# A change to a kernel

A Trainium2 kernel in raw Bass. Each change is traced through the code before it is run; then its result is given, and at the end why.

## The inputs

From the reference program:

~~~python
D_MODEL = 1024
BATCH = 1
SEQ = 512
DEPTH = 2
N_EVEN = (DEPTH + 1) // 2
N_ODD = DEPTH // 2
HG_HEADS = 4
HG_DK = 128
HG_DV = 128
HG_WIDTH = HG_HEADS * HG_DK
HG_CHUNK = 32
CV_CH = D_MODEL - HG_HEADS * HG_DV
CV_K = 31
IN_COLS = 4 * HG_WIDTH + 2 * CV_CH
POOL_WINDOWS = (2, 4, 8, 16)
POOL_GROUPS = len(POOL_WINDOWS)
POOL_CH = D_MODEL // POOL_GROUPS
MEM_LEN = 256
XA_HEADS = 4
XA_DH = D_MODEL // XA_HEADS
D_FF = -(-(8 * D_MODEL) // (3 * 256)) * 256
ALPHA = (2 * DEPTH) ** 0.25
BETA = (8 * DEPTH) ** -0.25
LN_EPS = 1e-5
RMS_EPS = 1e-6
N_A_LAYERS = DEPTH // 2
N_B_LAYERS = DEPTH - N_A_LAYERS
GLA_HEADS = 4
GLA_KEY_DIM = D_MODEL // 2
GLA_VAL_DIM = D_MODEL
GLA_HK = GLA_KEY_DIM // GLA_HEADS
GLA_HV = GLA_VAL_DIM // GLA_HEADS
GLA_GATE_RANK = 16
GLA_GATE_NORM = 16.0
GLA_CHUNK = 64
A_PROJ = 2 * GLA_KEY_DIM + 2 * GLA_VAL_DIM + GLA_GATE_RANK
SWA_HEAD_DIM = 64
SWA_Q_HEADS = D_MODEL // SWA_HEAD_DIM
SWA_GROUP = 8
SWA_KV_HEADS = SWA_Q_HEADS // SWA_GROUP
def setup_inputs(seed=0):
    out = dict(first_inputs(seed))
    for name, value in second_inputs(seed + 1).items():
        if name != "x":
            out[name + "_2"] = value
    return out
def setup_inputs(seed=0):
    import zlib
    import numpy as np
    out = dict(_drawn_inputs(seed))
    spreads = {}
    factors = {'lb_param': 4.502,
     'mem_ln_g': 8.0,
     'mem_ln_b': 3.469,
     'hg_norm_g': 8.0,
     'cv_b': 5.804,
     'cv_ln_g': 8.0,
     'cv_ln_b': 8.0,
     'pool_scale': 6.3,
     'a_onorm_2': 4.872,
     'kv_norm_2': 8.0,
     'b_sinks_2': 35.172,
     'ln_mlp_2': 3.784,
     'ln_final_2': 7.449}
    for name, (base, spread) in spreads.items():
        noise = np.random.default_rng([zlib.crc32(name.encode()), seed]).standard_normal(out[name].shape)
        drawn = base * np.exp(spread * noise) if base else spread * noise
        out[name] = __import__('jax').numpy.asarray(drawn.astype(out[name].dtype))
    for name, factor in factors.items():
        out[name] = (out[name] * factor).astype(out[name].dtype)
    return out
~~~

## The kernel

This version passes the check below. Parts that the changes do not touch are left out, as marked.

~~~python
import math
from contextlib import ExitStack
import numpy as np
import concourse.bass as bass
from concourse import mybir
F32 = mybir.dt.float32
F32R = mybir.dt.float32r
U32 = mybir.dt.uint32
ACT = mybir.ActivationFunctionType
ALU = mybir.AluOpType
AX = mybir.AxisListType
D, T, P = 1024, 512, 128
KT = D // P
TT = T // P
# ... lines 15 to 31 left out
UNITS = {}
N_UNITS = 0
for _name, _n in STAGES:
    UNITS[_name] = N_UNITS
    N_UNITS += _n
PARAMS = [("mem_g", 8), ("mem_b", 8), ("lb", 12), ("hg_g", 4), ("cv_b", 4), ("cv_g", 4), ("cv_lb", 4),
# ... lines 38 to 41 left out
          ("b_gk", 4), ("onorm", 2), ("kvn", 8), ("mix2_g0", 8), ("mix2_g1", 8), ("mlp2_g0", 8),
          ("mlp2_g1", 8), ("fin_g", 8)]
COL = {}
N_PARAMS = 0
# ... lines 46 to 52 stand in the diff
for _name, _n in CONSTS:
    CCOL[_name] = N_CONSTS
    N_CONSTS += _n
def rel_buckets():
    n = np.arange(128)
    large = 16 + (np.log(np.maximum(n, 1) / 16) / np.log(128 / 16) * 16).astype(np.int32)
    return np.where(n < 16, n, np.minimum(large, 31)).astype(np.int32)
def constants():
    c = np.zeros((128, N_CONSTS), np.float32)
    def put(name, a):
# ... lines 63 to 69 stand in the diff
    put("scan32", np.broadcast_to((t % 32 != 0).astype(np.float32), (128, 512)))
    put("scan64", np.broadcast_to((t % 64 != 0).astype(np.float32), (128, 512)))
    i, j = np.arange(128)[:, None], np.arange(BAND)[None, :]
    inside = [(i <= j) & (j < i + width) for width in POOL_W]
    put("window", np.concatenate(
        [near / np.float32(width) - (i == j) for near, width in zip(inside, POOL_W)]
        + [near / np.minimum(j + 1, width).astype(np.float32) - (i == j) for near, width in zip(inside, POOL_W)], axis=1))
    hot = np.zeros((33, 384), np.float32)
# ... lines 78 to 84 left out
def plan_banks():
    used, full = [0] * 8, [0] * 8
    def fill(key, bank, unit=None):
        FILL[key] = (bank, used[bank], 0, unit, full[bank] + 1, 0)
        used[bank] += 1
        full[bank] += unit is None
# ... lines 91 to 94 left out
        for key, b, unit in fills:
# ... lines 96 to 112 left out
    def norm(name, has_mean=True):
# ... lines 114 to 170 left out
        if it in SWA_QUERIES and it % 2 == 0:
# ... lines 172 to 191 left out
        for f in ups(name, "first", c, gated):
# ... lines 193 to 246 left out
    pairs("gq", 2), pairs("gk", 2), pairs("gg", 4), token_pair("gv", 0, TT), token_pair("gv", 1, TT)
    gla()
    pairs("go", 4)
# ... lines 250 to 261 stand in the diff
    for it in range(SWA_ITEMS + 2):
        swa(it)
    fill(("so", 0, 1), 1, UNITS["so"])
    for j in range(1, 4):
        pair("so", j)
# ... lines 267 to 271 left out
SUMMED = 2
# ... lines 273 to 288 left out
    def wait(self, n=None):
# ... lines 290 to 304 left out
SIGNALS = [
    "first_hi", "first_lo",
    "x_hi",
    "tile_ready",
# ... lines 309 to 326 left out
    "gate_ready",
    "scaled",
    "kpad_ready",
# ... lines 330 to 336 stand in the diff
        def new_sem(name):
            return ctx.enter_context(nc.semaphore(name))
        sem = {n: new_sem(n) for n in SIGNALS}
        first_half_loaded = new_sem("first_half_loaded")
        raw_loaded = [new_sem(f"raw_loaded{s}") for s in range(2)]
        x_loaded = [new_sem(f"x_loaded{s}") for s in range(4)]
        mem_loaded, prm_loaded, ident_loaded = new_sem("mem_loaded"), new_sem("prm_loaded"), new_sem("ident_loaded")
# ... lines 344 to 351 stand in the diff
        act_steps, dve_steps, out_stored = new_sem("act_steps"), new_sem("dve_steps"), new_sem("out_stored")
        ones_ready = new_sem("ones_ready")
        prm = sb(ctx, "prm", [P, N_PARAMS])
        ident = sb(ctx, "ident", [P, P])
        ones = sb(ctx, "ones", [P, P])
        skb = sb(ctx, "skb", [P, 16])
        tab = sb(ctx, "tab", [33, 16])
        rtok = sb(ctx, "rtok", [P, TT])
        lbs = sb(ctx, "lbs", [P, 3, 4])
        lbm = sb(ctx, "lbm", [P, 4])
        lb0 = sb(ctx, "lb0", [P, 4])
        lb1 = sb(ctx, "lb1", [P, 4])
        rmax = sb(ctx, "rmax", [P, 2, TT])
        rsum = sb(ctx, "rsum", [P, 2, TT])
# ... lines 366 to 372 stand in the diff
        w_hi = sb(ctx, "w_hi", [P, 2, UNIT], F32R)
        w_lo = sb(ctx, "w_lo", [P, 2, UNIT], F32R)
        xs = sb(ctx, "xs", [P, KT, T])
        xh = sb(ctx, "xh", [P, KT, T], F32R)
# ... lines 377 to 379 left out
        xl = sb(ctx, "xl", [P, KT, T], F32R)
        sum_x = sb(ctx, "sum_x", [P, T])
        sum_q = sb(ctx, "sum_q", [P, T])
        sq = sb(ctx, "sq", [P, 2, T])
        mean = sb(ctx, "mean", [P, T])
        rstd = sb(ctx, "rstd", [P, T])
        first = ExitStack()
# ... lines 387 to 404 left out
        keys, values = [mk, mk1], [mv, mv1]
# ... lines 406 to 440 left out
        scan64 = sb(gla_mem, "scan64", [P, T])
# ... lines 442 to 446 left out
        sf = sb(swa_mem, "sf", [P, KT * T])
        bias = sb(swa_mem, "bias", [P, 16, 2 * P])
        kk = sb(swa_mem, "kk", [P, 2, T])
        vt = sb(swa_mem, "vt", [P, TT * P])
        y_mem = ExitStack()
        yh = sb(y_mem, "yh", [P, KT, T], F32R)
        yl = sb(y_mem, "yl", [P, KT, T], F32R)
# ... lines 454 to 457 left out
        def bank(key):
            return banks[FILL[key][0]]
        def wait_full(eng, key, i=None):
            b, _, _, unit, n, per = FILL[key]
            if unit is None:
                eng.wait_ge(bank_full[b], at(i, per, n))
            else:
                eng.wait_ge(unit_used, at(i, per, unit + 1))
        def wait_free(eng, key, i=None):
            b, n, per = FILL[key][:3]
            if n:
                eng.wait_ge(bank_free[b], at(i, per, n))
        def wait_drained(eng, key, i=None):
            b, n, per = FILL[key][:3]
            eng.wait_ge(bank_free[b], at(i, per, n + 1))
        def free(ins, key):
            ins.then_inc(bank_free[FILL[key][0]], 1)
        def col(name, k=0):
            c = COL[name] + k
            return prm[:, c:c + 1]
        LN_TAIL = {"mixn0": "mix", "mixn1": "mix", "xan0": "xa", "xan1": "xa", "ffnn0": "ffn", "ffnn1": "ffn"}
        def pair_keys(stage, n=4):
            return [(stage, j, m) for j in range(n) for m in range(2)]
# ... lines 481 to 486 left out
        def _(sp):
            def load(s, n):
                sp.dma_start(w_raw[:, s, :], w[n, :, :]).then_inc(raw_loaded[s], 16)
            sp.dma_start(xs[:, 0:2, :], x[:, 0:2, :]).then_inc(x_loaded[0], 16)
            half = UNIT // 2
            sp.dma_start(w_raw[:, 0, 0:half], w[0, :, 0:half]).then_inc(first_half_loaded, 16)
            sp.dma_start(xs[:, 2:4, :], x[:, 2:4, :]).then_inc(x_loaded[1], 16)
            sp.dma_start(w_raw[:, 0, half:], w[0, :, half:]).then_inc(raw_loaded[0], 16)
            for c in range(2, 4):
                sp.dma_start(xs[:, 2 * c:2 * c + 2, :], x[:, 2 * c:2 * c + 2, :]).then_inc(x_loaded[c], 16)
# ... lines 497 to 502 left out
            for k in range(KT):
                sp.wait_ge(sem["out_ready"], k + 1)
                sp.dma_start(out[:, k, :], xs[:, k, :]).then_inc(out_stored, 16)
            sp.wait_ge(out_stored, 16 * KT)
        @block.gpsimd
        def _(pool):
            def const(dst, name, signal, rows=P):
                c = CCOL[name]
                pool.dma_start(dst, consts[0:rows, c:c + dict(CONSTS)[name]]).then_inc(signal, 16)
# ... lines 512 to 525 left out
            const(window[:, :, :, :].rearrange("p a g t -> p (a g t)"), "window", window_loaded)
# ... lines 527 to 529 left out
            pool.wait_ge(ones_ready, 4)
            pool.dma_start(wgk[112:128, :], w_gk2).then_inc(wgk_loaded, 16)
            const(gmask[:, :], "mask64", gmask_loaded)
# ... lines 533 to 544 stand in the diff
            def mm(dst, a, b, start, stop):
                return pe.matmul(dst, a, b, start=start, stop=stop)
            def mm3(dst, a, b, start, stop):
                mm(dst, a[0], b[0], start, False)
                mm(dst, a[0], b[1], False, False)
                return mm(dst, a[1], b[0], False, stop)
            def full(ins, key):
                b, _, _, unit, _, _ = FILL[key]
                ins.then_inc(bank_full[b] if unit is None else unit_used, 1)
            def weights(c, lo, n):
                return w_hi[:, c % 2, lo:lo + n], w_lo[:, c % 2, lo:lo + n]
            def tile_ready(k):
# ... lines 557 to 562 stand in the diff
                    pe.wait_ge(w_lo_ready, c + 1)
                for m in range(2):
                    wait_free(pe, (stage, j, m))
                for k in range(KT):
                    if ready:
                        ready(k)
                    for m in range(2):
                        last = mm3(bank((stage, j, m))[:, 0:n], weights(c, k * 256 + m * P, P), src(k), k == 0, k == KT - 1)
                        if k == KT - 1:
                            full(last, (stage, j, m))
# ... lines 573 to 587 left out
            def layer_norm_sums(name, x_at, wait_tile, tiles=KT, all_tiles=False):
# ... lines 589 to 611 left out
            def xs_at(k):
                return xs[:, k, :]
            def residual_norm(name, keys_, all_tiles=False):
                layer_norm_sums(name, xs_at, lambda k: wait_drained(pe, keys_[k]), all_tiles=all_tiles)
            def rms_norm_sums(name):
                key = (name, "sq")
                seen.next("sq_used", KT - SUMMED - 1)
                wait_free(pe, key)
                mm(bank(key)[:, :], ones[:, :], sum_q[:, :], True, False)
                squares_of_last(key)
# ... lines 622 to 730 left out
            def cross_attention(l):
                name = f"xa{l}"
                def step(h):
# ... lines 734 to 759 left out
                    if 1 <= h <= HEADS:
                        g = h - 1
                        seen.next("p_ready")
                        for mt in range(MT):
                            key = (name, "pT", g, mt)
                            wait_free(pe, key)
                            for t in range(TT):
                                last = pe.transpose(bank(key)[:, t * P:(t + 1) * P],
                                                    pr[:, g % 2, t, mt * P:(mt + 1) * P], ident[:, :])
                            full(last, key)
                return step
# ... lines 771 to 776 stand in the diff
                        pe.wait_ge(w_lo_ready, at(i, per, c + 1))
                        for m in range(2):
                            wait_free(pe, (name, tag, which, m), i)
                        for k in range(KT):
# ... lines 781 to 787 stand in the diff
                        ready = None
                        c += 1
                def down(tag, c, chunk, i=None):
                    pe.wait_ge(w_lo_ready, at(i, per, c + 1))
                    pe.wait_ge(sem["h_ready"], at(i, 4, 2 * (base + chunk) + 2))
                    for m in range(KT):
                        key = (name, tag, "d", m)
                        wait_free(pe, key, i)
                        for k in range(2):
                            last = mm3(bank(key)[:, :], weights(c, k * D + m * P, P),
# ... lines 798 to 955 left out
            for j in range(4):
                feature_unit("go", j, ready=tile_ready if j == 0 else None)
            pe.wait_ge(onehot_loaded, 16)
            pe.wait_ge(table_loaded, 16)
            wait_free(pe, ("vec", 0))
            full(mm(bank(("vec", 0))[0:16, 0:384], tab[:, :], kk[0:33, 0, 0:384], True, True), ("vec", 0))
            def tile_and_sums(name):
                def ready(k):
                    tile_ready(k)
                    if k == 2:
# ... lines 966 to 991 stand in the diff
                if it == 0:
                    wait_drained(pe, ("sk", 0, 1))
                if it == 2:
                    wait_drained(pe, ("svT", 0))
                if it < SWA_ITEMS:
                    hp, nn = it // 2, it % 2
                    if nn == 0:
                        wait_drained(pe, ("sq", hp // 2, hp % 2))
# ... lines 1000 to 1002 left out
                    for n in range(2):
                        blk = 2 * nn + n
                        lo = max(blk - 1, 0) * P
                        wd = (blk + 1) * P - lo
                        for j in range(2):
                            r = slice(64 * j, 64 * j + 64)
                            last = mm(bank(keys_[j])[:, (n + 1) * 256 - wd:(n + 1) * 256], qv[r, hp, blk * P:(blk + 1) * P],
                                      kk[r, hp // 4, lo:lo + wd], True, True)
# ... lines 1011 to 1017 stand in the diff
                    key = ("swa", "o", hp)
                    if nn == 0:
                        wait_free(pe, key)
# ... lines 1021 to 1032 left out
                    if nn == 1:
                        full(last, key)
                if 1 <= it <= SWA_ITEMS:
                    g = it - 1
                    nn = g % 2
                    for j in range(2):
                        key = ("swa", "pT", g, j)
                        seen.next("p_ready")
                        wait_free(pe, key)
                        pv = mh[:, g % 2, j, :]
                        for s_ in range(1 if nn == 0 else 0, 4):
# ... lines 1044 to 1050 stand in the diff
                    pe.wait_ge(w_lo_ready, c + 1)
                    wait_free(pe, (stage, j, m))
                for k in tiles:
                    if ready:
                        ready(k)
                    last = mm3(bank((stage, j, m))[:, :], weights(c, k * 256 + m * P, P), src(k), k == 0, k == KT - 1)
                    if k == KT - 1:
                        full(last, (stage, j, m))
# ... lines 1059 to 1065 stand in the diff
                a = slice(t * P, (t + 1) * P)
                last = pe.transpose(bank(("svT", 0))[:, a], vf[:, a], ident[:, :])
# ... lines 1068 to 1078 stand in the diff
        def _(act):
            seen = Seen(act, sem)
            steps = Tally(act, act_steps)
            def give(ins, name):
                ins.then_inc(sem[name], 1)
            def split_hi(c, i=None, per=0):
                if c >= N_UNITS:
                    return
                act.wait_ge(raw_loaded[c % 2], at(i, 8 * per, 16 * (c // 2 + 1)))
                if c >= 2:
                    act.wait_ge(unit_used, at(i, per, c - 1))
                act.activation(w_hi[:, c % 2, :], w_raw[:, c % 2, :], ACT.Copy).then_inc(w_hi_ready, 1)
            def drain(key, dst, src, func=ACT.Copy, i=None, **kw):
                wait_full(act, key, i)
                free(act.activation(dst, src, func, **kw), key)
            def drain_pair(stage, j, dst, n=T, func=ACT.Copy, **kw):
                for m in range(2):
                    drain((stage, j, m), dst(m), bank((stage, j, m))[:, 0:n], func, **kw)
            def high(k, src, scale=None, dst=None):
                kw = {} if scale is None else {"scale": scale}
                give(act.activation((xh if dst is None else dst)[:, k, :], src, ACT.Copy, **kw), "x_hi")
            def square(k, src):
                if k == 2 or k >= 4:
                    seen.next("sq_used")
                give(act.activation(sq[:, k % 2, :], src, ACT.Square), "sq_ready")
# ... lines 1104 to 1116 left out
            def rms_stats(name):
                wait_drained(act, (name, "sq"))
                inverse_root(rstd[:, :], "rstd_ready")
            def apply_norm(param, l, then, n, stage=None, between=None):
                def copy_out(j):
# ... lines 1122 to 1124 left out
                    else:
                        f = 512 * "ab".index(stage[3])
                        for t in range(MT * j):
                            drain((stage, 0, t), mv1[:, t * D + f:t * D + f + T], bank((stage, 0, t))[:, :])
                for k in range(KT):
# ... lines 1130 to 1138 left out
                    give(act.activation(xs[:, k, :], xs[:, k, :], ACT.Identity, scale=col(f"{param}_g{l}", k),
                                        bias=col(f"{param}_b{l}", k)), "xn_ready")
# ... lines 1141 to 1149 left out
            def high_of_xs(k):
                own_xn()
                high(k, xs[:, k, :])
            def residual(keys, c0, n_units, norm, n=D, first=0, gain=None):
                for j in range(n_units):
                    if j >= first:
                        split_hi(c0 + j + 1)
# ... lines 1157 to 1173 stand in the diff
                k_ = 2 if gate else 1
                per = 2 * (k_ + 1)
                trips = LOOP_TRIPS[gate]
                def up(tag, c, chunk, i=None):
                    if not (gate and tag == "first"):
                        split_hi(c + 1, i, per)
                    if gate:
                        for m in range(2):
                            key = (name, tag, "g", m)
                            drain(key, sil[:, m, :], bank(key)[:, :], ACT.Silu, i)
                        split_hi(c + 2, i, per)
                    for m in range(2):
                        if gate:
                            wait_drained(act, (name, tag, "u", m), i)
                            src = hid[:, m, :]
                        else:
                            act.wait_ge(sem["hf_ready"], at(i, 4, 2 * (base - 2 * FFN_CHUNKS + chunk) + m + 1))
                            src = hid[:, chunk % 2, m, :]
# ... lines 1192 to 1202 left out
                if not gate:
                    up("late", c, 2 * trips + 1)
                    down(c + k_)
                    c += k_ + 1
# ... lines 1207 to 1213 stand in the diff
                        seen.next("b_ready", HEADS)
                    if h:
                        seen.next("kq_ready")
                        wait_full(act, (name, "kend", h - 1))
                    give(act.activation(eb[:, :], b_[:, h, :], ACT.Exp, scale=scale), "eb_ready")
                    give(act.activation(kend[:, :], b_[:, h, :], ACT.Exp, scale=-scale), "eb_ready")
                def unit(j):
                    if filler:
# ... lines 1222 to 1226 left out
                        else:
                            for t in range(MT * (jj % 2)):
                                f = t * D + jj // 2 * T
                                drain((stage, jj // 2, t), mv[:, f:f + T], bank((stage, jj // 2, t))[:, :])
# ... lines 1231 to 1240 left out
                for h in range(HEADS):
# ... lines 1242 to 1258 left out
                    for d in range(dv):
                        drain((name, "o", h, d), out_tile(h, d), bank((name, "o", h, d))[:, :])
# ... lines 1261 to 1281 left out
            def cross_attention(l):
                name = f"xa{l}"
                def step(h):
                    if h >= 2:
                        key = (name, "pT", h - 2, 0)
                        drain(key, pT[:, h % 2, 0, :], bank(key)[:, :])
                    if h < HEADS:
                        seen.next("rowmax_ready")
                        for t in range(TT):
                            key = (name, "s", h, t // 2)
                            last = act.activation(pr[:, h % 2, t, :], bank(key)[:, (t % 2) * MEM:(t % 2 + 1) * MEM], ACT.Exp,
                                                  bias=rmax[:, h % 2, t:t + 1], accum_out=rsum[:, h % 2, t:t + 1])
# ... lines 1294 to 1352 left out
            def values_out():
                for t in range(TT):
                    drain(("v", 0, t), hv[:, t, :], bank(("v", 0, t))[:, :])
# ... lines 1356 to 1370 left out
            for l in range(2):
# ... lines 1372 to 1375 left out
                queries_ahead(lambda j: j and split_hi(UNITS[f"xq{l}"] + j + 1),
                              lambda j: drain_pair(f"xq{l}", j, lambda m: qf[:, 2 * j + m, :], scale=0.0625),
# ... lines 1378 to 1385 left out
                if l == 0:
                    n = UNITS[FILLER["ffnn0"]] + 2
                    seen.skip("tile_ready", POOL_TILES)
                    def values_out(g):
                        for half in range(2):
                            key = ("pool", "z", g, half)
                            drain(key, zt[:, g, 2 * half:2 * half + 2, :],
                                  bank(key)[:, :].rearrange("p (t n) -> p t n", t=2))
                    def scaled(k):
                        seen.next("tile_ready")
# ... lines 1396 to 1454 left out
            def gated_values_out(p):
                for t in range(TT):
                    key = ("gv", p, t)
                    drain(key, gv[:, t, p * T:(p + 1) * T], bank(key)[:, :], scale=rtok[:, t:t + 1])
            split_hi(UNITS["gv"] + 1)
            split_hi(UNITS["gv"] + 2)
            gated_values_out(0)
            split_hi(UNITS["gv"] + 3)
            split_hi(UNITS["gv"] + 4)
            linear_attention("gla", 64, gb, geb, genb, kend_gla, 1.0 / 16.0, 2, lambda h, d: mh[:, h % 2, d, :], None,
                             lambda: gated_values_out(1))
# ... lines 1466 to 1486 stand in the diff
                    lo = P if it % 2 == 0 else 0
                    for j in range(2):
                        key = ("swa", "pT", it - 2, j)
                        drain(key, spT[:, it % 2, j, lo:T], bank(key)[:, lo:T])
                if it < SWA_ITEMS:
                    hp, nn = it // 2, it % 2
                    for j in range(2):
                        wait_drained(act, ("swa", "s", it, j))
                        for n in range(2):
                            lo = P if 2 * nn + n == 0 else 0
                            s_ = mh[:, it % 2, j, n * 256 + lo:(n + 1) * 256]
                            act.activation(s_, s_, ACT.Exp, scale=-1.0, bias=rmax[:, it % 2, 2 * j + n:2 * j + n + 1],
                                           accum_out=rsum[:, it % 2, 2 * j + n:2 * j + n + 1])
                        h = 2 * hp + j
                        give(act.activation(rsnk[:, it % 2, 2 * j:2 * j + 2], rmax[:, it % 2, 2 * j:2 * j + 2], ACT.Exp,
                                            bias=skb[:, h:h + 1]), "e_ready")
                if it in SWA_QUERIES and it % 4 == 0:
                    split_hi(UNITS["sq"] + 2 + it // 4)
                if it == SWA_ITEMS:
                    split_hi(UNITS["so"] + 1)
                if it >= 2 and it % 2:
# ... lines 1508 to 1515 stand in the diff
            residual(pair_keys("so"), UNITS["so"], 4, None, first=1, gain="mlp2_g1")
            rms_stats("r3")
            chunks("mlp1")
            rms_stats("fin")
        @block.vector
        def _(dve):
# ... lines 1522 to 1524 left out
            def give(ins, name):
                ins.then_inc(sem[name], 1)
                made[name] = made.get(name, 0) + 1
            def own(name):
                dve.wait_ge(sem[name], made[name])
            def split_lo(c, i=None, per=0):
                if c >= N_UNITS:
                    return
                dve.wait_ge(w_hi_ready, at(i, per, c + 1))
                dve.tensor_tensor(w_lo[:, c % 2, :], w_raw[:, c % 2, :], w_hi[:, c % 2, :].bitcast(F32), ALU.subtract)\
                   .then_inc(w_lo_ready, 1)
            def rest(k, src, gain=None, hi=None, lo=None):
                h, l = (xh if hi is None else hi)[:, k, :].bitcast(F32), (xl if lo is None else lo)[:, k, :]
                seen.next("x_hi")
                if gain is None:
                    return dve.tensor_tensor(l, src, h, ALU.subtract)
                return dve.scalar_tensor_tensor(l, src, gain, h, ALU.mult, ALU.subtract)
            def add_to_sums(k, has_mean, x_at, tiles=KT):
                if k == 0 or k >= tiles - SUMMED:
                    return
                seen.next("sq_ready", 2 if k == 1 else 1)
                if has_mean:
                    if k > 1:
                        dve.wait_ge(dve_steps, sum_step[0])
                    sum_step[0] = steps.step(dve.tensor_tensor(sum_x[:, :], x_at(0) if k == 1 else sum_x[:, :], x_at(k), ALU.add))
                if k > 1:
                    own("sq_used")
                give(dve.tensor_tensor(sum_q[:, :], sq[:, 0, :] if k == 1 else sum_q[:, :], sq[:, k % 2, :], ALU.add), "sq_used")
                if k == tiles - SUMMED - 1:
                    seen.skip("sq_ready", SUMMED)
# ... lines 1555 to 1561 stand in the diff
                    for m in range(2):
# ... lines 1563 to 1568 stand in the diff
                    if 1 <= j and k <= last:
                        wait_drained(dve, keys[j])
                        add_to_sums(j, has_mean, xs_at)
            def add(k, key, alpha=None, i=None):
                wait_full(dve, key, i)
                if alpha is None:
                    free(dve.tensor_tensor(xs[:, k, :], xs[:, k, :], bank(key)[:, :], ALU.add), key)
                else:
                    free(dve.scalar_tensor_tensor(xs[:, k, :], xs[:, k, :], alpha, bank(key)[:, :], ALU.mult, ALU.add), key)
# ... lines 1578 to 1588 left out
            def normalise(name, n, x_at, tiles, then, unit=None, stage=None, split_behind=None, split_ahead=None):
# ... lines 1590 to 1600 left out
                for k in range(tiles):
# ... lines 1602 to 1611 left out
                    if k == split_behind:
                        split_lo(unit + 1)
                then(tiles - 1)
                if unit is not None and split_behind is None:
                    split_lo(unit + 3 if stage else unit + 1)
            def rest_of_xs(k):
                seen.skip("xn_ready", 1)
                give(rest(k, xs[:, k, :]), "tile_ready")
            def scale_residual():
                for k in range(KT):
# ... lines 1622 to 1630 stand in the diff
                k_ = 2 if gate else 1
                per = 2 * (k_ + 1)
                trips = LOOP_TRIPS[gate]
                def up(tag, c, chunk, i=None):
                    if not (gate and tag == "first"):
                        split_lo(c + 1, i, per)
                    if gate:
                        split_lo(c + 2, i, per)
                        if tag == "first":
# ... lines 1640 to 1648 left out
                    if not gate:
                        for m in range(2):
                            h = hid[:, chunk % 2, m, :]
                            wait_drained(dve, (name, tag, "u", m), i)
                            dve.scalar_tensor_tensor(h, h, 0.0, h, ALU.max, ALU.mult).then_inc(sem["hf_ready"], 1)
# ... lines 1654 to 1671 left out
                if not gate:
                    up("late", c, 2 * trips + 1)
                    down("late", c + k_)
                    c += k_ + 1
# ... lines 1676 to 1683 stand in the diff
                    for m in range(2):
                        ct = 2 * pair + m
                        a, u = cacc[:, ct, :], cu[:, m, j:j + T]
                        wj = col("cv_w", ct * TAPS + j)
                        if j == 0:
                            ins = dve.tensor_scalar(a, u, wj, col("cv_b", ct), ALU.mult, ALU.add)
                        else:
                            dve.wait_ge(dve_steps, done[m])
                            ins = dve.scalar_tensor_tensor(a, u, wj, a, ALU.mult, ALU.add)
# ... lines 1693 to 1702 left out
            def linear_attention(name, chunk, q, k, b_, eb, kend, mask, states, dv, out_tile, gate_at, gain_at, filler, after_first=None, before_last=None):
# ... lines 1704 to 1721 left out
                def state_steps(h, t):
# ... lines 1723 to 1726 left out
                    for c in range(n):
                        i = t * cpt + c
                        src = bank(key)[:, c * w_:(c + 1) * w_]
# ... lines 1730 to 1734 left out
                        else:
                            ins = dve.scalar_tensor_tensor(to, states[:, (i % slots) * w_:(i % slots + 1) * w_],
# ... lines 1737 to 1752 left out
                        give(rest(dv * h + d, out_tile(h, d)), "tile_ready")
# ... lines 1754 to 1832 left out
                give(rest(k, xs[:, k, :]), "tile_ready")
            for half, ready in ((slice(0, UNIT // 2), "first_lo"), (slice(UNIT // 2, UNIT), None)):
# ... lines 1835 to 1838 left out
                dve.tensor_tensor(w_lo[:, 0, half], w_raw[:, 0, half], w_hi[:, 0, half].bitcast(F32), ALU.subtract)\
                   .then_inc(sem[ready] if ready else w_lo_ready, 1)
                if ready:
                    for k in range(2, 4):
                        give(rest(k, xs[:, k, :]), "tile_ready")
            for k in range(4, KT):
                give(rest(k, xs[:, k, :]), "tile_ready")
# ... lines 1846 to 1875 left out
            conv["it"] = conv_taps(0)
# ... lines 1877 to 1899 left out
            conv["it"] = conv_taps(1)
# ... lines 1901 to 1932 left out
            for l in range(2):
# ... lines 1934 to 1943 left out
                if l == 0:
                    normalise("ffnn0", D, xs_at, KT, rest_of_xs, UNITS[FILLER["ffnn0"]], FILLER["ffnn0"], split_ahead=3)
                    keys = [("pool", 0, m) for m in range(KT)]
                    for k in range(KT):
                        seen.next("scaled")
                        wait_full(dve, keys[k])
# ... lines 1950 to 1989 left out
            for j in range(4):
                split_lo(UNITS["gg"] + j + 1)
                for m in range(2):
                    key = ("gg", j, m)
                    wait_full(dve, key)
                    free(dve.tensor_tensor(gg[:, 2 * j + m, :], bank(key)[:, :], rstd[:, :], ALU.mult), key)
            dve.memset(sum_x[:, :], 0.0)
            dve.wait_ge(gmask_loaded, 16)
            give(dve.memset(kend_gla, 0.0), "kpad_ready")
            for j in range(4):
                split_lo(UNITS["gv"] + j + 1)
# ... lines 2001 to 2021 stand in the diff
                wait_full(dve, key)
                free(dve.tensor_tensor(kk[:, m, :], bank(key)[:, :], rstd[:, :], ALU.mult), key)
            split_lo(UNITS["sv"] + 1)
            key = ("sv", 0, 0)
# ... lines 2026 to 2032 stand in the diff
                free(dve.scalar_tensor_tensor(qv[:, 2 * j + m, :], bank(key)[:, :], -0.125, rstd[:, :], ALU.mult, ALU.mult), key)
# ... lines 2034 to 2041 stand in the diff
                    for j in range(2):
                        seen.next("e_ready")
                        d_ = rinv[:, g % 2, 2 * j:2 * j + 2]
# ... lines 2045 to 2048 left out
                        for n in range(2):
                            lo = P if g % 2 == 0 and n == 0 else 0
# ... lines 2051 to 2053 left out
                if it < SWA_ITEMS:
                    hp, nn = it // 2, it % 2
                    for j in range(2):
                        key, h = ("swa", "s", it, j), 2 * hp + j
                        wait_full(dve, key)
                        for n in range(2):
                            lo = P if 2 * nn + n == 0 else 0
                            a = slice(n * 256 + lo, (n + 1) * 256)
                            last = dve.tensor_tensor_reduce(mh[:, it % 2, j, a], bank(key)[:, a], bias[:, h, lo:], 1.0, nskb[:, h:h + 1],
                                                            ALU.add, ALU.min, rmax[:, it % 2, 2 * j + n:2 * j + n + 1])
                        free(last, key)
                if it in SWA_QUERIES and it % 2:
                    scaled_queries(1 + it // 4, it // 2 % 2)
                if it in SWA_QUERIES and it % 4 == 1:
                    split_lo(UNITS["sq"] + 2 + it // 4)
                if it == SWA_ITEMS + 1:
                    split_lo(UNITS["so"] + 1)
# ... lines 2071 to 2084 stand in the diff
            mean_square(("fin", "sq"), D)
            seen.next("rstd_ready")
            for k in range(KT):
                give(dve.scalar_tensor_tensor(xs[:, k, :], xs[:, k, :], col("fin_g", k), rstd[:, :], ALU.mult, ALU.mult), "out_ready")
# ... lines 2089 to 2133 left out
    return np.concatenate([out[name] for name, _ in STAGES])
# ... lines 2135 to 2143 left out
    return np.concatenate([v[name].reshape(n, P) for name, n in PARAMS]).T
# ... lines 2145 to 2162 left out
        args.append(nc.dram_tensor(name, a.shape, mybir.dt.from_np(a.dtype), kind="ExternalInput").ap())
# ... lines 2164 to 2168 left out
~~~

## The check

Each version is built for the chip and then run in the instruction-level simulator with its race detector on. The run must end, and the outputs must be finite and agree with the reference within bounds. A version can fail by a data race, a semaphore race, a deadlock, NaN or inf, wrong values, a read of memory that it has not written, or a refusal by the build. The simulator fills memory that was never written with NaN and refuses most reads of bytes that still belong to an earlier tile.

## Change 1, to the kernel above

~~~diff
--- before.py
+++ after.py
@@ -46,7 +46,7 @@
 for _name, _n in PARAMS:
     COL[_name] = N_PARAMS
     N_PARAMS += _n
-CONSTS = [("ident", 128), ("flip", 128), ("mask32", 128), ("mask64", 128), ("scan32", 512), ("scan64", 512),
+CONSTS = [("ident", 128), ("mask32", 128), ("mask64", 128), ("scan32", 512), ("scan64", 512),
           ("window", 2 * 4 * 144), ("onehot", 384)]
 CCOL = {}
 N_CONSTS = 0
@@ -63,7 +63,6 @@
         c[:a.shape[0], CCOL[name]:CCOL[name] + a.shape[1]] = a
     i, j = np.arange(128)[:, None], np.arange(128)[None, :]
     put("ident", (i == j).astype(np.float32))
-    put("flip", (i + j == 127).astype(np.float32))
     put("mask32", ((i <= j) & (i // 32 == j // 32)).astype(np.float32))
     put("mask64", ((i <= j) & (i // 64 == j // 64)).astype(np.float32))
     t = np.arange(512)
@@ -250,12 +249,8 @@
     fill(("vec", 0), 4)
     norm("r1", False)
     chunks("mlp0", False)
-    for m in range(2):
-        fill(("bias", m), 4 + m % 2)
     norm("r2", False)
     pairs("sk", 1)
-    for m in range(2, 8):
-        fill(("bias", m), 4 + m % 2)
     fill(("sv", 0, 0), 2 * (UNITS["sv"] % 2), UNITS["sv"])
     pair("sq", 0)
     fill(("svT", 0), 6)
@@ -330,7 +325,7 @@
     "out_ready",
 ]
 def build(nc, x, mem, params, consts, table, w_gk2, sinks, w, out):
-    scratch = nc.dram_tensor("rel_scratch", [16, 384], F32, kind="Internal").ap()
+    scratch = nc.dram_tensor("rel_scratch", [16, P, 384], F32, kind="Internal").ap()
     with ExitStack() as ctx:
         def sb(stack, name, shape, dt=F32):
             return stack.enter_context(nc.sbuf_tensor(name, shape, dt))
@@ -344,8 +339,7 @@
         scan32_loaded, hmask_loaded = new_sem("scan32_loaded"), new_sem("hmask_loaded")
         window_loaded, sinks_loaded, table_loaded = new_sem("window_loaded"), new_sem("sinks_loaded"), new_sem("table_loaded")
         wgk_loaded, scan64_loaded, gmask_loaded = new_sem("wgk_loaded"), new_sem("scan64_loaded"), new_sem("gmask_loaded")
-        onehot_loaded, vec_stored, hankel_loaded = new_sem("onehot_loaded"), new_sem("vec_stored"), new_sem("hankel_loaded")
-        flip_loaded = new_sem("flip_loaded")
+        onehot_loaded, vec_stored, bias_loaded = new_sem("onehot_loaded"), new_sem("vec_stored"), new_sem("bias_loaded")
         w_hi_ready, w_lo_ready, unit_used = new_sem("w_hi_ready"), new_sem("w_lo_ready"), new_sem("unit_used")
         bank_full = [new_sem(f"bank_full{b}") for b in range(8)]
         bank_free = [new_sem(f"bank_free{b}") for b in range(8)]
@@ -366,7 +360,7 @@
         rsnk = sb(ctx, "rsnk", [P, 2, TT])
         rinv = sb(ctx, "rinv", [P, 2, TT])
         hdec = sb(ctx, "hdec", [P, 2, 16])
-        hmask = gmask = flip = sb(ctx, "mask", [P, P])
+        hmask = gmask = sb(ctx, "mask", [P, P])
         nskb = sb(ctx, "nskb", [P, 16])
         sb(ctx, "row_pad", [P, 120])
         w_raw = sb(ctx, "w_raw", [P, 2, UNIT])
@@ -533,12 +527,11 @@
             const(scan64[:, :], "scan64", scan64_loaded)
             pool.wait_ge(unit_used, UNITS["mlp0"])
             const(kk[0:33, 0, 0:384], "onehot", onehot_loaded, 33)
-            const(flip[:, :], "flip", flip_loaded)
             wait_drained(pool, ("vec", 0))
-            pool.dma_start(scratch, vt[0:16, 0:384]).then_inc(vec_stored, 16)
+            pool.dma_start(scratch, vt[0:16, 0:384].unsqueeze(1).broadcast_to([16, P, 384])).then_inc(vec_stored, 16)
             pool.wait_ge(vec_stored, 16)
-            hankel = bass.AP(tensor=scratch.tensor, offset=0, ap=[[1, P], [384, 16], [1, 2 * P]])
-            pool.dma_start(sf[:, :].rearrange("p (h k) -> p h k", h=16), hankel).then_inc(hankel_loaded, 16)
+            shifted = bass.AP(tensor=scratch.tensor, offset=127, ap=[[383, P], [P * 384, 16], [1, 2 * P]])
+            pool.dma_start(bias[:, :, :], shifted).then_inc(bias_loaded, 16)
         @block.tensor
         def _(pe):
             seen = Seen(pe, sem)
@@ -557,6 +550,8 @@
                 seen.next("tile_ready")
             def xtile(k):
                 return xh[:, k, :], xl[:, k, :]
+            def ytile(k):
+                return yh[:, k, :], yl[:, k, :]
             def feature_unit(stage, j, src=xtile, n=T, ready=None):
                 c = UNITS[stage] + j
                 if c:
@@ -771,6 +766,7 @@
             def chunks(name, ready):
                 U, base, gate = UNITS[name], chunk_base[name], gated[name]
                 hh, hl = (fhh, fhl) if gate else (mhh, mhl)
+                src = xtile if gate else ytile
                 k_ = 2 if gate else 1
                 def up(tag, c, i=None, ready=None):
                     for which in ("g", "u") if gate else ("u",):
@@ -781,7 +777,7 @@
                             if ready:
                                 ready(k)
                             for m in range(2):
-                                last = mm3(bank((name, tag, which, m))[:, :], weights(c, k * 256 + m * P, P), xtile(k),
+                                last = mm3(bank((name, tag, which, m))[:, :], weights(c, k * 256 + m * P, P), src(k),
                                            k == 0, k == KT - 1)
                                 if k == KT - 1:
                                     full(last, (name, tag, which, m))
@@ -966,26 +962,13 @@
                         rms_norm_sums(name)
                 return ready
             chunks("mlp0", tile_and_sums("r1"))
-            pe.wait_ge(hankel_loaded, 16)
-            pe.wait_ge(flip_loaded, 16)
-            def bias_tile(m):
-                wait_free(pe, ("bias", m))
-                full(mm(bank(("bias", m))[:, :], flip[:, :], sf[:, m * T:(m + 1) * T], True, True), ("bias", m))
-            def kv_ready(k):
-                tile_ready(k)
-                if k == 3:
-                    rms_norm_sums("r2")
-            bias_tile(0)
-            bias_tile(1)
-            ytile = lambda k: (yh[:, k, :], yl[:, k, :])
-            feature_unit("sk", 0, ytile, ready=kv_ready)
-            for m in range(2, 8):
-                bias_tile(m)
+            feature_unit("sk", 0, ready=tile_ready)
+            rms_norm_sums("r2")
             c = UNITS["sv"]
             pe.wait_ge(w_lo_ready, c + 1)
             wait_free(pe, ("sv", 0, 0))
             for k in range(KT):
-                last = mm3(bank(("sv", 0, 0))[:, :], weights(c, k * P, P), ytile(k), k == 0, k == KT - 1)
+                last = mm3(bank(("sv", 0, 0))[:, :], weights(c, k * P, P), xtile(k), k == 0, k == KT - 1)
             full(last, ("sv", 0, 0))
             qv = sf[:, :].rearrange("p (k t) -> p k t", k=KT)
             def swa(it):
@@ -1011,7 +994,7 @@
                             if n == 1:
                                 full(last, keys_[j])
                 if it in SWA_QUERIES:
-                    half_unit("sq", 1 + it // 4, it // 2 % 2, range(4 * (it % 2), 4 * (it % 2) + 4), xtile)
+                    half_unit("sq", 1 + it // 4, it // 2 % 2, range(4 * (it % 2), 4 * (it % 2) + 4), ytile)
                 if it >= 2:
                     g = it - 2
                     hp, nn = g // 2, g % 2
@@ -1044,7 +1027,7 @@
                             last = pe.transpose(bank(key)[:, s_ * P:(s_ + 1) * P], pv[:, s_ * P:(s_ + 1) * P], ident[:, :])
                         full(last, key)
                 if it in SO_TILES:
-                    half_unit("so", 0, 0, SO_TILES[it], ytile, head_ready)
+                    half_unit("so", 0, 0, SO_TILES[it], xtile, head_ready)
             def half_unit(stage, j, m, tiles, src, ready=None):
                 c = UNITS[stage] + j
                 if tiles[0] == 0:
@@ -1059,7 +1042,7 @@
             def head_ready(k):
                 wait_drained(pe, ("swa", "o", k))
             SO_TILES = {SO_FIRST: range(0, 4), SO_FIRST + 2: range(4, 5), SO_FIRST + 3: range(5, 6), SO_FIRST + 4: range(6, 7)}
-            feature_unit("sq", 0, ready=tile_ready)
+            feature_unit("sq", 0, ytile, ready=tile_ready)
             wait_drained(pe, ("sv", 0, 0))
             wait_free(pe, ("svT", 0))
             for t in range(TT):
@@ -1068,11 +1051,11 @@
             full(last, ("svT", 0))
             for it in range(SWA_ITEMS + 2):
                 swa(it)
-            half_unit("so", 0, 1, range(0, 7), ytile)
-            half_unit("so", 0, 0, range(7, 8), ytile, head_ready)
-            half_unit("so", 0, 1, range(7, 8), ytile)
+            half_unit("so", 0, 1, range(0, 7), xtile)
+            half_unit("so", 0, 0, range(7, 8), xtile, head_ready)
+            half_unit("so", 0, 1, range(7, 8), xtile)
             for j in range(1, 4):
-                feature_unit("so", j, ytile)
+                feature_unit("so", j)
             chunks("mlp1", tile_and_sums("r3"))
             rms_norm_sums("fin")
         @block.scalar
@@ -1157,17 +1140,11 @@
                     for m in range(2):
                         k = 2 * j + m
                         wait_drained(act, keys[k])
-                        if k == KT - 1 and gain:
-                            late_high(gain, keys[k], range(1))
+                        if gain:
+                            high(k, xs[:, k, :], col(gain, k), yh)
                         square(k, xs[:, k, :])
-                if gain:
-                    late_high(gain, keys[KT - 1], range(1, KT))
                 if norm:
                     mean_stats(norm, n, split=behind(norm))
-            def late_high(gain, last_key, tiles=range(KT)):
-                wait_full(act, last_key)
-                for k in tiles:
-                    high(k, xs[:, k, :], col(gain, k))
             def chunks(name, final_squares=True):
                 U, base, gate = UNITS[name], chunk_base[name], gated[name]
                 hid, hh = (fh, fhh) if gate else (mh, mhh)
@@ -1207,7 +1184,10 @@
                 down(c)
                 for k in range(KT):
                     wait_drained(act, (name, "last", "d", k))
-                    square(k, xs[:, k, :])
+                    if name == "mlp0":
+                        high(k, xs[:, k, :], col("kvn", k))
+                    else:
+                        square(k, xs[:, k, :])
             def linear_attention(name, chunk, b_, eb, kend, kpad, scale, dv, out_tile, filler, last_values, before_last=None):
                 def prepare(h):
                     if h == 0:
@@ -1466,21 +1446,12 @@
             residual(pair_keys("go"), UNITS["go"], 4, None, gain="mlp2_g0")
             rms_stats("r1")
             chunks("mlp0")
-            wait_full(act, ("mlp0", "last", "d", KT - 1))
+            split_hi(UNITS["sk"] + 1)
             for k in range(KT):
-                high(k, xs[:, k, :], col("kvn", k), yh)
-            def drain_bias(m):
-                key = ("bias", m)
-                drain(key, bias[:, 2 * m:2 * m + 2, :], bank(key)[:, :].rearrange("p (h k) -> p h k", h=2), scale=-1.0)
-            drain_bias(0)
-            drain_bias(1)
+                square(k, xs[:, k, :])
+            for k in range(KT):
+                high(k, xs[:, k, :], col("mix2_g1", k), yh)
             rms_stats("r2")
-            high(0, xs[:, 0, :], col("mix2_g1", 0))
-            high(1, xs[:, 1, :], col("mix2_g1", 1))
-            split_hi(UNITS["sk"] + 1)
-            for k in range(2, KT):
-                drain_bias(k)
-                high(k, xs[:, k, :], col("mix2_g1", k))
             split_hi(UNITS["sv"] + 1)
             def swa(it):
                 if it >= 2:
@@ -1508,8 +1479,9 @@
                     hp = (it - 2) // 2
                     key = ("swa", "o", hp)
                     wait_full(act, key)
-                    high(hp, bank(key)[:, :], dst=yh)
+                    high(hp, bank(key)[:, :])
             split_hi(UNITS["sq"] + 1)
+            act.wait_ge(bias_loaded, 16)
             drain(("svT", 0), vt[:, :], bank(("svT", 0))[:, :])
             for it in range(SWA_ITEMS + 2):
                 swa(it)
@@ -1555,7 +1527,7 @@
             sum_step = [0]
             def xs_at(k):
                 return xs[:, k, :]
-            def residual(keys, c0, n_units, has_mean, alpha=None, first=0):
+            def residual(keys, c0, n_units, has_mean, alpha=None, first=0, gain=None):
                 for j in range(n_units):
                     if j >= first:
                         split_lo(c0 + j + 1)
@@ -1563,6 +1535,8 @@
                         k = 2 * j + m
                         add(k, keys[k], alpha)
                         sums_behind(k, keys, has_mean)
+                    for k in (2 * j, 2 * j + 1) if gain else ():
+                        give(rest(k, xs[:, k, :], col(gain, k), yh, yl), "tile_ready")
             def sums_behind(k, keys, has_mean):
                 last = KT - SUMMED - 1
                 for j in (k - 1, k) if k == last else (k - 1,):
@@ -1622,9 +1596,6 @@
                     last = dve.tensor_scalar(xs[:, k, :], xs[:, k, :], ALPHA, None, ALU.mult)
                 steps.step(last)
                 steps.wait()
-            def late_rest(gain, l):
-                for k in range(KT):
-                    give(rest(k, xs[:, k, :], col(f"{gain}_g{l}", k)), "tile_ready")
             def chunks(name, has_mean):
                 U, base, gate = UNITS[name], chunk_base[name], gated[name]
                 hid, hh, hl = (fh, fhh, fhl) if gate else (mh, mhh, mhl)
@@ -1676,8 +1647,18 @@
                 keys = last_down_keys(name)
                 for k in range(KT):
                     add(k, keys[k])
-                    sums_behind(k, keys, has_mean)
-                split_lo(c + 1)
+                    if name == "mlp0":
+                        if k == 1:
+                            split_lo(c + 1)
+                        if k:
+                            wait_drained(dve, keys[k - 1])
+                            give(rest(k - 1, xs[:, k - 1, :], col("kvn", k - 1)), "tile_ready")
+                    else:
+                        sums_behind(k, keys, has_mean)
+                if name == "mlp0":
+                    wait_drained(dve, keys[KT - 1])
+                    give(rest(KT - 1, xs[:, KT - 1, :], col("kvn", KT - 1)), "tile_ready")
+                split_lo(c + 2 if name == "mlp0" else c + 1)
             def conv_taps(pair):
                 done = [0, 0]
                 for j in range(TAPS):
@@ -2001,21 +1982,18 @@
             seen.next("gate_ready")
             linear_attention("gla", 64, gq, gk, gb, geb, genb, gmask[:, :], gs, 2, lambda h, d: mh[:, h % 2, d, :],
                              lambda h, d: gg[:, 2 * h + d, :], lambda h, d: col("onorm", d), None)
-            residual(pair_keys("go"), UNITS["go"], 4, False)
-            late_rest("mlp2", 0)
+            residual(pair_keys("go"), UNITS["go"], 4, False, gain="mlp2_g0")
             mean_square(("r1", "sq"), D)
             key = ("vec", 0)
             wait_full(dve, key)
-            free(dve.tensor_copy(vt[0:16, 0:384], bank(key)[0:16, 0:384]), key)
+            free(dve.tensor_scalar(vt[0:16, 0:384], bank(key)[0:16, 0:384], -1.0, None, ALU.mult), key)
             seen.next("rstd_ready")
             chunks("mlp0", False)
+            for k in range(1, KT - SUMMED):
+                add_to_sums(k, False, xs_at)
             for k in range(KT):
-                give(rest(k, xs[:, k, :], col("kvn", k), yh, yl), "tile_ready")
+                give(rest(k, xs[:, k, :], col("mix2_g1", k), yh, yl), "tile_ready")
             mean_square(("r2", "sq"), D)
-            for k in range(KT):
-                if k == 2:
-                    split_lo(UNITS["sk"] + 1)
-                give(rest(k, xs[:, k, :], col("mix2_g1", k)), "tile_ready")
             seen.next("rstd_ready")
             for m in range(2):
                 key = ("sk", 0, m)
@@ -2026,7 +2004,6 @@
             wait_full(dve, key)
             free(dve.tensor_tensor(vf[:, :], bank(key)[:, :], rstd[:, :], ALU.mult), key)
             qv = sf[:, :].rearrange("p (k t) -> p k t", k=KT)
-            wait_full(dve, ("bias", 7))
             def scaled_queries(j, m):
                 key = ("sq", j, m)
                 wait_full(dve, key)
@@ -2034,8 +2011,7 @@
             dve.wait_ge(sinks_loaded, 16)
             steps.step(dve.tensor_scalar(nskb[:, :], skb[:, :], -1.0, None, ALU.mult))
             steps.wait()
-            for m in range(8):
-                wait_drained(dve, ("bias", m))
+            dve.wait_ge(bias_loaded, 16)
             def swa(it):
                 if 1 <= it <= SWA_ITEMS:
                     g = it - 1
@@ -2071,14 +2047,13 @@
                 if it >= 4 and it % 2 == 0:
                     hp = (it - 4) // 2
                     key = ("swa", "o", hp)
-                    free(rest(hp, bank(key)[:, :], hi=yh, lo=yl), key)
+                    free(rest(hp, bank(key)[:, :]), key)
             split_lo(UNITS["sq"] + 1)
             for m in range(2):
                 scaled_queries(0, m)
             for it in range(SWA_ITEMS + 3):
                 swa(it)
-            residual(pair_keys("so"), UNITS["so"], 4, False, first=1)
-            late_rest("mlp2", 1)
+            residual(pair_keys("so"), UNITS["so"], 4, False, first=1, gain="mlp2_g1")
             mean_square(("r3", "sq"), D)
             seen.next("rstd_ready")
             chunks("mlp1", False)
~~~

### Trace

1. The hunks in order:
- `CONSTS` loses `flip`, and so does `put`.
- The bank plan loses eight `("bias", m)` fills on banks 4 and 5.
- `scratch` becomes [16, 128, 384].
- `hankel_loaded` and `flip_loaded` give way to `bias_loaded`.
- Pool stores `vt` 128 times over and loads `bias` directly.
- PE: `ytile` moves up. mlp0, mlp1 and sq read yh/yl, while sk, sv and so read xh/xl. `rms_norm_sums("r2")` follows sk.
- ACT: `late_high` goes. `residual` writes yh per tile. The mlp0 tail writes kvn tiles to xh, then come squares, then mix2 tiles to yh.
- DVE: `rest` calls move to match, `split_lo` moves, `vec` is scaled by -1, and the `bias` waits become `bias_loaded`.

2. Does the new address give the same table? Partition p starts at 127 + 383p = 384p + (127 - p), which is copy p, element 127 - p. For p=0 the elements are 127..382, and for p=127 they are 0..255. Per head the highest offset is 48768 + 255 = 49023, below 128*384 = 49152. The old flip matmul gave hankel row 127-p, element 127-p+k, with `scale=-1.0` at the drain. The sign now sits in `tensor_scalar(..., -1.0, None, ALU.mult)`, an fp32 PSUM-to-SBUF operation that VectorE may do. Values agree.

3. DMA ordering. `wait_drained(pool, ("vec", 0))` covers the DVE write of `vt`, and `pool.wait_ge(vec_stored, 16)` covers the scratch read. The store has 16*128 = 2048 runs of 1536 B, and the load 2048 runs of 1 KiB. Neither side steps partitions in a later dimension; the SBUF source repeats with step 0, and a repeated source is allowed by the Trainium skill's page on DMA. Destinations name each element once.

4. Who last used the bytes of `bias` and `vt`? The `vec` free comes after DVE's `go` residual, so DVE, PE and ACT have left the gla stage. Later, ACT overwrites `vt` with svT, and the pool's DMA read might still be open. The added `act.wait_ge(bias_loaded, 16)` before that drain closes it. DVE reads `bias` in `swa` after `dve.wait_ge(bias_loaded, 16)`.

5. Removed waits. `wait_full(dve, ("bias", 7))` protected `sf` from `scaled_queries` while PE read the hankel. PE no longer reads it and no DMA writes it, so nothing is left to protect.

6. Run the `go` residual by hand. At j=0, ACT waits for drained key 0, does high0 and square0, then high1 and square1. DVE does add0 and add1, then rest0 and rest1 on x_hi. At k=2, DVE runs add2, then sums for tile 1 (sq_ready 2) and gives sq_used 1, which square2 waits for. At k=4, square4 waits for sq_used 2, given in `sums_behind(3)`. At k=5, DVE sums tile 4 on sq_ready 5 and tile 5 on sq_ready 6; square5 needs only sq_used 3, given at k=4. Squares 6 and 7 need 4 and 5. No cycle. `rest` reads an `xs` tile DVE itself just wrote, but x_hi follows ACT's `wait_drained` on that tile, so the same-engine read is ordered.

7. mlp0 tail. ACT: for k=0..7 `wait_drained`, then high kvn to xh. The last readers of xh were the go units, complete before go's residual finished. DVE: add0; add1, `split_lo(sk)`, rest0; and so on; rest7 last; then `split_lo(c + 2)`, i.e. sk+1. ACT meets it with `split_hi(UNITS["sk"] + 1)` right after `chunks`, needing unit_used of sk, which mlp0's completion supplies. The split_hi of sk must sit in ACT's `down`, whose body is left out, but the earlier version's DVE also needed it with no other printed source. ACT did not depend on the end of DVE's tail there, and does not here.

8. Squares of r2. ACT square0 and square1 give sq_ready 2; DVE tile 1 gives sq_used 1; square2 proceeds. Tile 5 needs six squares and gives sq_used 5; square7 waits for 5. The last two are skipped by DVE and left to `squares_of_last`. Then eight mix2 highs and eight rests match one for one in x_hi order.

9. tile_ready order: 8 tiles mlp2_g0 (first mlp0 unit), 8 kvn (sk), 8 mix2 (sq unit 0, `ytile`), 8 mlp2_g1. PE consumes them in that order. kvn data is in xh for sk and sv; mix2 data is in yh.

10. Could r2 after sk block? The plan fills r2 before sk. Previously r2 was issued at k == 3 with sk's banks already claimed, so the banks are distinct, and per-bank counts do not see the swap. DVE frees r2 in `mean_square` before it touches sk. No cycle.

11. Overwrites of yh and xh. The mix2 highs follow mlp0's last downs, so all ups have read yh. In `swa`, `high(hp, bank)` writes xh only after sk and sv; the swa scores need kk and queries made after them. The so residual writes yh after PE's last sq half unit, since so unit 0 is issued later. `so` reads xh while yh is rewritten, so the two do not meet.

12. New lifetime: yh/yl now live through mlp0 and mlp1 beside mh, mhh and mhl. Do they share bytes? The lines after `yl` and those placing mhh and mhl are left out. mh must be disjoint from swa and y memory, being used with both, and three unseen lines between `xh` and `xl` could hold mh, mhh and mhl. Nothing printed shows an overlap. A gla buffer under yh would be finished by the first go drain.

13. Banks 4 and 5: plan and uses of `bias` vanish together, so `FILL` counts stay matched. No printed use remains of `flip`, `late_high` or `late_rest`. SBUF does not grow.

14. Forecast: the counts, orders and values all close. The riskiest new access is ACT writing yh during the `go` residual, with mlp0 reading it beside mhh/mhl; ordering is closed by `wait_drained(act, keys[k])` and tile_ready, and only the unseen placement leaves doubt. The pool write of `bias` is closed by `wait_drained(pool, ("vec", 0))` and `bias_loaded`. A pass is expected.

Verdict before the run: it passes the check (chance of passing: 83 in 100).

### Result

The version passed the check. It also gave the right result on a Trainium2 chip.

## Why change 1 passed

A near version failed with a data race:

~~~text
RaceCondition: Single-core race (core 0)
WRITE(vt) without proper synchronization with prior op READ(vt) that updates vec_stored to 16, but this WRITE only waited on vec_stored >= 0. The prior op is SDMA packets on SWDGE queue 0 (qPoolDynamic) engines 0,1,2,3,4,5,6,7,8,9,10,11,12,13,14,15 (#12 on engine 0).
Prior Instruction I-128 :  PL DMACopy wait:S[bank_free4]>=74 out=[dt.float32@rel_scratch_set:[[384, 2048], [1, 1], [1, 384]]] in=[dt.float32@vt_set:[[512, 16], [0, 128], [1, 384]]] queue=qPoolDynamic mode=Copy oob_is_err=True cce_op=AluOpType.bypass single_packet=False ant_dge_precooked=False  update:S[vec_stored]+=16
[cut]
~~~

From that version to this one:

~~~diff
--- before.py
+++ after.py
@@ -1482,4 +1482,5 @@
                     high(hp, bank(key)[:, :])
             split_hi(UNITS["sq"] + 1)
+            act.wait_ge(bias_loaded, 16)
             drain(("svT", 0), vt[:, :], bank(("svT", 0))[:, :])
             for it in range(SWA_ITEMS + 2):
~~~

The weak place is `vt`. Pool's store reads `vt[0:16, 0:384]`, now 128 times over, and ACT later overwrites it with `drain(("svT", 0), vt[:, :], ...)`. In the kernel before the change, PE waited for `hankel_loaded` before `bias_tile`, and ACT drained those banks, so its later `vt` write stood behind the store. The change removes that chain. The path to svT (`vf` from DVE, PE's transposes) does not pass DVE's `dve.wait_ge(bias_loaded, 16)`, since DVE frees `("sv", 0, 0)` before that wait.

The replacement is `act.wait_ge(bias_loaded, 16)` directly before the drain. Pool issues the `bias` load only after `pool.wait_ge(vec_stored, 16)`, so the full `bias_loaded` count implies that the store has finished reading. The near version differs by this one line. Its message names `WRITE(vt)` against the DMA's `READ(vt)`, with a wait of only `vec_stored >= 0`; it does not print the writing instruction, which is likely the svT drain.

The deciding rule is the Trainium skill's, on its DMA page: the full completion increment is what shows that a transfer is finished. The checker's message applies the same rule to the overwritten source.

The trace in hindsight. The forecast was right. Step 4 decided it: it asked whether "the pool's DMA read might still be open" and closed this with the added ACT wait. It left implicit that Pool waits for `vec_stored` before the load that raises `bias_loaded`. Step 5 listed the removed `("bias", 7)` wait but not `pe.wait_ge(hankel_loaded, 16)`, the old protection of `vt`, and step 14 ranked the yh write above this one. Steps 7, 10 and 12 rested partly on left-out lines: the source of sk's high half, the r2 bank, and the placement of mh, mhh and mhl. The pass settles these for this build; the chip run also gave the right result.

To carry over. When a change removes a consumer of a DMA's result, list the later overwrites of that DMA's source buffer that were ordered only through that consumer, and check that each writing engine now has its own chain of waits to the DMA's completion.
